# A change to a kernel

A Trainium2 kernel in Tile for eight cores. Each change is traced through the code before it is run; then its result is given, and at the end why.

## The inputs

From the reference program:

~~~python
D_MODEL = 1024
BATCH = 1
SEQ = 128
DEPTH = 2
DEC_BATCH = 1
DEC_SEQ = 512
PAST_LEN = 128
GRID_W = 64
POOL_WINDOWS = (2, 4, 8, 16)
POOL_GROUPS = 4
POOL_CH = D_MODEL // 16
POOL_WIDTH = POOL_GROUPS * POOL_CH
FNET_HEADS = 4
FNET_CH = D_MODEL // 16
FNET_WIDTH = FNET_HEADS * FNET_CH
ATTN_HEADS = 4
QK_DIM = D_MODEL // 16
V_DIM = 2 * QK_DIM
Q_WIDTH = ATTN_HEADS * 2 * QK_DIM
ATTN_WIDTH = ATTN_HEADS * V_DIM
IN_WIDTH = POOL_WIDTH + FNET_WIDTH + 2 * Q_WIDTH + ATTN_WIDTH
MIX_WIDTH = POOL_WIDTH + FNET_WIDTH + ATTN_WIDTH
IN_SPLITS = (POOL_WIDTH, POOL_WIDTH + FNET_WIDTH, POOL_WIDTH + FNET_WIDTH + Q_WIDTH, POOL_WIDTH + FNET_WIDTH + 2 * Q_WIDTH)
D_FF = 2816
N_MOD = 9
ROPE_BASE = 10000.0
ROPE_AXIS_DIM = QK_DIM // 2
Q_BLOCK = 128
ATTN_SCALE = QK_DIM ** -0.5
EPS = 1e-6
kernel_name = 'hybrid_pool_fourier_diffattn_prefix_step'
_drawn_inputs = setup_float32
def setup_float32(seed: int = 0) -> dict:
    key = jax.random.key(0)
    ks = jax.random.split(key, 25)
    def nrm(i, shape, s):
        return jax.random.normal(ks[i], shape, jnp.float32) * s
    return {
        'x_prompt': nrm(0, (BATCH, SEQ, D_MODEL), 1.0),
        'x_sample': nrm(1, (DEC_BATCH, DEC_SEQ, D_MODEL), 1.0),
        'cache_k': nrm(2, (DEC_BATCH, DEPTH, PAST_LEN, ATTN_HEADS, 2 * QK_DIM), 1.0),
        'cache_v': nrm(3, (DEC_BATCH, DEPTH, PAST_LEN, ATTN_HEADS, V_DIM), 1.0),
        'c': nrm(4, (DEC_BATCH, D_MODEL), 1.0),
        'c_ctx': nrm(5, (D_MODEL,), 1.0),
        'norm_g': 1.0 + nrm(6, (DEPTH, 3, D_MODEL), 0.1),
        'ada_w': nrm(7, (DEPTH, D_MODEL, N_MOD * D_MODEL), 0.5 * D_MODEL ** -0.5),
        'ada_b': nrm(8, (DEPTH, N_MOD * D_MODEL), 0.02),
        'ffn1_wi': nrm(9, (DEPTH, D_MODEL, 2 * D_FF), D_MODEL ** -0.5),
        'ffn1_wo': nrm(10, (DEPTH, D_FF, D_MODEL), D_FF ** -0.5),
        'ffn2_wi': nrm(11, (DEPTH, D_MODEL, 2 * D_FF), D_MODEL ** -0.5),
        'ffn2_wo': nrm(12, (DEPTH, D_FF, D_MODEL), D_FF ** -0.5),
        'w_in': nrm(13, (DEPTH, D_MODEL, IN_WIDTH), D_MODEL ** -0.5),
        'w_out': nrm(14, (DEPTH, MIX_WIDTH, D_MODEL), MIX_WIDTH ** -0.5),
        'q_norm_g': 1.0 + nrm(15, (DEPTH, QK_DIM), 0.1),
        'k_norm_g': 1.0 + nrm(16, (DEPTH, QK_DIM), 0.1),
        'lam_q1': nrm(17, (DEPTH, QK_DIM), 0.1),
        'lam_k1': nrm(18, (DEPTH, QK_DIM), 0.1),
        'lam_q2': nrm(19, (DEPTH, QK_DIM), 0.1),
        'lam_k2': nrm(20, (DEPTH, QK_DIM), 0.1),
        'attn_out_g': 1.0 + nrm(21, (DEPTH, V_DIM), 0.1),
        'pool_w': nrm(22, (DEPTH, POOL_GROUPS, POOL_CH, POOL_CH), POOL_CH ** -0.5),
        'pool_scale': 1.0 + nrm(23, (DEPTH, POOL_WIDTH), 0.1),
        'fnet_w': nrm(24, (DEPTH, FNET_HEADS, FNET_CH, FNET_CH), FNET_CH ** -0.5),
    }
def setup_float32(seed=0):
    import zlib
    import numpy as np
    out = dict(_drawn_inputs(seed))
    spreads = {}
    factors = {'q_norm_g': 5.733,
     'lam_q1': 8.0,
     'lam_k1': 7.757,
     'lam_q2': 2.868,
     'lam_k2': 8.0,
     'attn_out_g': 2.683,
     'pool_scale': 2.994}
    for name, (base, spread) in spreads.items():
        noise = np.random.default_rng([zlib.crc32(name.encode()), seed]).standard_normal(out[name].shape)
        drawn = base * np.exp(spread * noise) if base else spread * noise
        out[name] = jnp.asarray(drawn.astype(out[name].dtype))
    for name, factor in factors.items():
        out[name] = (out[name] * factor).astype(out[name].dtype)
    return out
def setup_inputs():
    return {k: jnp.asarray(v).astype(jnp.bfloat16) for k, v in setup_float32(0).items()}
~~~

## The kernel

This version passes the check below. Parts that the changes do not touch are left out, as marked.

~~~python
import math
import numpy as np
import ml_dtypes
import concourse.bass as bass
from concourse import mybir
from concourse.kernels.custom_comms.mesh import tile_mesh_allgather_device, tile_mesh_alltoall_device
BF = mybir.dt.bfloat16
F32 = mybir.dt.float32
ALU = mybir.AluOpType
ACTF = mybir.ActivationFunctionType
AX = mybir.AxisListType
GROUPS = [list(range(8))]
# ... lines 13 to 16 left out
EPS = 1e-6
SCALE = 64 ** -0.5
LAM_INIT = [0.8 - 0.6 * math.exp(-0.3 * l) for l in range(2)]
P_, S0, S1 = 0, 1, 2
STREAMS = [(512, 128, 1, 0), (0, 256, 2, 1), (256, 256, 2, 1)]
FT = [(0, 128), (128, 128), (256, 96)]
# ... lines 23 to 39 left out
def _tables():
# ... lines 41 to 68 left out
    for r in range(8):
        for L in (512, 128):
            if r < 4:
                m1, m2 = pool(L, (2, 4, 8, 16)[r]), np.zeros((L, L))
            else:
                m1, m2 = dft(L)
# ... lines 75 to 93 left out
    return dict(cos=_bf(cos), sin=_bf(sin), rotT=_bf(rot.T), big=_bf(big), small=_bf(small), ac=_bf(ac),
                mask=mask, sel=sel, blk=_bf(blk), ident=_bf(np.eye(128)))
def kernel(tc, ins, outs):
    nc = tc.nc
    V, S, P, T, SY = nc.vector, nc.scalar, nc.gpsimd, nc.tensor, nc.sync
# ... lines 99 to 102 left out
    with ExitStack() as es:
        wp = es.enter_context(tc.sbuf_pool(name="wp", bufs=1))
        ap = es.enter_context(tc.sbuf_pool(name="ap", bufs=2))
        pz = es.enter_context(tc.psum_pool(name="pz", bufs=2))
        py = es.enter_context(tc.psum_pool(name="py", bufs=2))
        pm = es.enter_context(tc.psum_pool(name="pm", bufs=2))
        es.enter_context(tc.manual_schedule(engines={ET.PE, ET.Activation, ET.DVE, ET.SP, ET.Pool}))
        def wt(shape, name, dt=BF):
            return wp.tile(shape, dt, name=name)
        def at(shape, name, dt=BF, bufs=None):
            return ap.tile(shape, dt, name=name) if bufs is None else ap.tile(shape, dt, name=name, bufs=bufs)
        def zt():
            return pz.tile([128, 2, 512], F32, name="zt")
        def yt(shape=(128, 512), dt=F32):
            return py.tile(list(shape), dt, name="yt")
        def mt(shape=(128, 512), dt=F32):
            return pm.tile(list(shape), dt, name="mt")
        def bcast(dst, src, pattern, stream):
            tile_mesh_allgather_device(tc, dst, src, pattern, replica_groups=GROUPS, stream=stream)
        last = [None]
        def mm(*a, **k):
            last[0] = T.matmul(*a, **k)
        def load(out, in_, gate=None):
            d = SY.dma_start(out=out, in_=in_)
            g = last[0] if gate is None else gate
            if g is not None and gate is not False:
# ... lines 129 to 134 stand in the diff
        adas = [[None] * 3 for _ in range(2)]
        def load_ada(l, g, gate=None):
            a, b = ADA[g]
            adas[l][g] = wp.tile([128, (b - a) * 128], BF, name=f"ada{g}")
            load(adas[l][g][:], ins["ada_w"][l, :, a * 128:b * 128], gate)
        load_ada(0, 0, False)
        ident = wt([128, 128], "ident")
        load(ident[:], con["ident"][:, :], False)
        xs_raw = wt([128, 4, 128], "xs_raw")
        xp_raw = wt([128, 128], "xp_raw")
        vec_raw = wt([12, 128], "vec_raw")
        load(xp_raw[:], ins["x_prompt"][0, :, :], False)
        load(vec_raw[0:6, :], ins["norm_g"][:, :, :].rearrange("l s f -> (l s) f"), False)
        adab_raw = [wt([72, 128], f"adab_raw{l}") for l in range(2)]
        load(adab_raw[0][:], ins["ada_b"][0, :].rearrange("(g p) -> g p", p=128), False)
        load(xs_raw[:], ins["x_sample"][0, :, :].rearrange("(t p) f -> p t f", p=128), False)
        wi, wo = {}, {}
        def load_wi(l, which, j, gate=None):
            if j == 0:
                wi[l, which] = wt([128, 8, 2, FC], f"wi{which}")
            src = ins[f"ffn{which}_wi"]
            load(wi[l, which][:, :, j, :], src[l, :, bass.ds(pid * FC + j * FF, FC)].rearrange("(k p) f -> p k f", p=128),
                 gate)
        def load_wo(l, which, gate=None):
            o = wt([128, 3, D], f"wo{which}")
            so = ins[f"ffn{which}_wo"]
# ... lines 161 to 167 stand in the diff
        V.memset(neghalf[:], -0.5)
        cond = wt([128, 2], "cond")
        S.activation(cond[:], cond_raw[:], ACTF.Silu)
        mods = [wt([128, 72, 2], f"mods{l}", F32) for l in range(2)]
        ownm = [wt([128, 9, 2], f"ownm{l}", F32) for l in range(2)]
        gmod = [wt([128, 3, 2], f"gmod{l}", F32) for l in range(2)]
        adab = [wt([128, 72], f"adab{l}", F32) for l in range(2)]
        vec = wt([128, 12], "vec", F32)
        adrc = {}
        def ada_mm(l, g):
            a, b = ADA[g]
            n = (b - a) * 2
            ps = mt((128, n))
            for i in range(b - a):
                mm(ps[:, 2 * i:2 * i + 2], adas[l][g][:, i * 128:(i + 1) * 128], cond[:], start=True, stop=True)
            part = at([128, n], f"adpart{g}", F32, bufs=1)
            r = V.tensor_copy(part[:], ps[:])
            rc = at([128, 8, n], f"adrecv{g}", F32, bufs=1)
            bcast(rc[:], part[:], "R p f -> S p R f", "ada")
            adrc[l, g] = rc
            return r
        def ada_post(l, g):
            a, b = ADA[g]
            rc = adrc[l, g]
            mv = mods[l][:, a:b, :]
            r = V.tensor_reduce(mv.rearrange("p g c -> p (g c)"), rc[:].rearrange("p r f -> p f r"), axis=AX.X, op=ALU.add)
            V.tensor_tensor(mv, mv, adab[l][:, a:b].unsqueeze(2).to_broadcast([128, b - a, 2]), op=ALU.add)
            m0, m1 = a // 8, b // 8
            V.tensor_copy(ownm[l][:, m0:m1, :].unsqueeze(2),
                          mv.rearrange("p (m k) c -> p m k c", k=8)[:, :, bass.ds(pid, 1), :])
            for s in range(3):
                if m0 <= 3 * s + 1 < m1:
                    V.scalar_tensor_tensor(gmod[l][:, s, :], ownm[l][:, 3 * s + 1, :], 1.0,
                                           vec[:, 3 * l + s:3 * l + s + 1].to_broadcast([128, 2]), op0=ALU.add, op1=ALU.mult)
                if s != 1 and m0 <= 3 * s + 2 < m1:
                    V.tensor_scalar(ownm[l][:, 3 * s + 2, 0:1], ownm[l][:, 3 * s + 2, 0:1], 0.25, None, op0=ALU.mult)
                    V.tensor_scalar(ownm[l][:, 3 * s + 2, 1:2], ownm[l][:, 3 * s + 2, 1:2], 0.5, None, op0=ALU.mult)
            return r
        xT = wt([128, 640], "xT", F32)
        HO = [2, 0, 0]
        hT = [wt([128, 8, HO[i] + n + 2 * t], f"hT{i}") for i, (_, n, t, _c) in enumerate(STREAMS)]
        yrecv = [wt([128, 8, n], f"yrecv{i}") for i, (_, n, t, _c) in enumerate(STREAMS)]
        msgs, sqs = [None] * 3, [None] * 3
        def norm_sq(ci):
            c0, n, t, c = STREAMS[ci]
            msgs[ci] = at([128, n + 2 * t], f"msg{ci}", bufs=1)
            sqs[ci] = at([128, n], f"sq{ci}", bufs=1)
            S.activation(sqs[ci][:], xT[:, c0:c0 + n], ACTF.Square)
        def norm_msg(l, s, ci):
            c0, n, t, c = STREAMS[ci]
            return V.tensor_scalar(msgs[ci][:, 0:n], xT[:, c0:c0 + n], gmod[l][:, s, c:c + 1], None, op0=ALU.mult)
        def norm_ss(ci):
            c0, n, t, c = STREAMS[ci]
            ps = mt((128, t))
            for i in range(t):
                mm(ps[:, i:i + 1], sqs[ci][:, i * 128:(i + 1) * 128], ones[:], start=True, stop=True)
            hl = msgs[ci][:, n:n + 2 * t].rearrange("p (t j) -> p t j", j=2)
            V.tensor_copy(hl[:, :, 0], ps[:])
            V.tensor_tensor(hl[:, :, 1], ps[:], hl[:, :, 0], op=ALU.subtract)
        def norm_send(l, s, ci):
            if ci == P_:
                V.tensor_copy(hT[P_][:, :, 0:2], mods[l][:, 24 * s:24 * s + 8, :])
            bcast(hT[ci][:, :, HO[ci]:], msgs[ci][:], "R p f -> S p R f", f"h{ci}")
        def norm_a(l, s, ci):
            norm_sq(ci)
            norm_msg(l, s, ci)
# ... lines 234 to 247 stand in the diff
            rb = at([128, t], f"rb{ci}")
            V.tensor_copy(rb[:], rs[:])
            ps = mt((128, n))
            for i in range(t):
                mm(ps[:, i * 128:(i + 1) * 128], rb[:, i:i + 1].to_broadcast([128, 128]), ident[:], start=True, stop=True)
            rT = at([128, width], f"rT{ci}", bufs=1)
# ... lines 254 to 270 stand in the diff
                g = at([128, n], f"g{ci}_{f}", bufs=1)
                if pr:
                    u = at([128, n], "gu", bufs=1)
                    V.tensor_scalar(u[0:fm], tt[0:fm, 0, :], cb[0:fm, f, 0, c:c + 1], None, op0=ALU.add)
                    th = at([128, n], "gth")
                    S.activation(th[0:fm], u[0:fm], ACTF.Tanh, scale=0.5)
                    v = at([128, n], "gv")
                    V.scalar_tensor_tensor(v[0:fm], tt[0:fm, 1, :], cb[0:fm, f, 1, c:c + 1], u[0:fm], op0=ALU.add, op1=ALU.mult)
                    def fin_():
                        V.scalar_tensor_tensor(g[0:fm], th[0:fm], 1.0, v[0:fm], op0=ALU.add, op1=ALU.mult)
                else:
                    sl = at([128, n], f"sl{ci}")
                    S.activation(sl[0:fm], tt[0:fm, 0, :], ACTF.Silu, bias=cb[0:fm, f, 0, c:c + 1])
                    def fin_():
                        V.scalar_tensor_tensor(g[0:fm], tt[0:fm, 1, :], cb[0:fm, f, 1, c:c + 1], sl[0:fm], op0=ALU.add,
# ... lines 286 to 334 stand in the diff
        def residual(l, s, ci, y):
            c0, n, t, c = STREAMS[ci]
            dst = fin[ci][:] if l == 1 and s == 2 else xT[:, c0:c0 + n]
            V.scalar_tensor_tensor(dst, y, ownm[l][:, 3 * s + 2, c:c + 1], xT[:, c0:c0 + n], op0=ALU.mult, op1=ALU.add)
        def recv(l, s, ci):
            c0, n, t, c = STREAMS[ci]
            r = yrecv[ci]
            V.tensor_tensor(r[:, 0:4, :], r[:, 0:4, :], r[:, 4:8, :], op=ALU.add)
            V.tensor_tensor(r[:, 0:2, :], r[:, 0:2, :], r[:, 2:4, :], op=ALU.add)
            u1 = at([128, n], f"u1_{ci}", F32, bufs=1)
            V.tensor_tensor(u1[:], r[:, 0, :], r[:, 1, :], op=ALU.add)
            residual(l, s, ci, u1[:])
        def final(ci):
            c0, n, t, c = STREAMS[ci]
            tm = at([128, t, 128], f"tm{ci}", bufs=1)
            ps = mt((128, t, 128), BF)
            for i in range(t):
                T.transpose(ps[:, i, :], fin[ci][:, i * 128:(i + 1) * 128], ident[:])
            V.tensor_copy(tm[:], ps[:])
            full = ap.tile([128, t, 8, 128], BF, name=f"full{ci}", tag=f"snd{ci}", bufs=1)
            bcast(full[:], tm[:], "R p t f -> S p t R f", f"h{ci}")
            fv = full[:].rearrange("p t r f -> p t (r f)")
            if ci == P_:
# ... lines 358 to 361 left out
        def load_win(l):
            a = wt([128, 8, 2, 128], "wqk_")
            b = wt([128, 8, 192], "wvu_")
            win = ins["w_in"]
            def cols(first, n, scale, sh=0):
                base = ((pid >> 1) & 3) * scale + first if sh else pid * scale + first
                return win[l, :, bass.ds(base, n)].rearrange("(k p) f -> p k f", p=128)
            load(a[:, :, 1, :], cols(1024, 128, 128, 1))
            load(a[:, :, 0, :], cols(512, 128, 128, 1))
            load(b[:, :, 0:128], cols(1536, 128, 128, 1))
            load(b[:, :, 128:192], cols(0, 64, 64))
            wqk[l], wvu[l] = a, b
        def load_small(l):
            kraw[l] = wt([128, 128], "kraw_")
            vraw[l] = wt([128, 128], "vraw_")
            load(kraw[l][:], ins["cache_k"][0, l, :, 0, :])
            load(vraw[l][:], ins["cache_v"][0, l, :, 0, :])
# ... lines 379 to 381 left out
            load(polw[l][:], ins["pool_w"][l, bass.ds(pid & 3, 1), :, :].rearrange("o c d -> (o c) d"))
            load(fnew[l][:], ins["fnet_w"][l, bass.ds(pid & 3, 1), :, :].rearrange("o c d -> (o c) d"))
            load(pscl[l][:], ins["pool_scale"][l, bass.ds((pid & 3) * 64, 64)].rearrange("(p o) -> p o", o=1))
        def load_wout(l):
# ... lines 386 to 401 left out
        def load_tabs():
            load(rotT[:], con["rotT"][:, :])
            load(blk[:], con["blk"][:, :])
            load(ac[:], own("ac"))
            load(mask[:], own("mask"))
            load(sel[:], own("sel"))
            load(small[:], own("small"))
        def load_lam():
# ... lines 410 to 414 left out
        def prep_lam_a():
# ... lines 416 to 418 left out
        def prep_lam_b():
# ... lines 420 to 426 left out
        def prep_sin():
# ... lines 428 to 431 left out
        def prep_mix(l):
            kT = wt([128, 640], "kT_")
            vv = wt([128, 5, 192], "vv_")
            tp = mt((128, 128), BF)
# ... lines 436 to 449 left out
            sc = wt([64, 1], "sc_", F32)
# ... lines 451 to 456 left out
        def prep_cos(l):
# ... lines 458 to 462 left out
        def prep_cvu(l):
# ... lines 464 to 473 left out
        def mix_in(l, ci):
# ... lines 475 to 477 left out
            pr = ci == P_
            off = HO[ci]
            rs, _ = rstd_a(ci)
# ... lines 481 to 498 left out
            rT = rstd_b(ci, rs, w)
# ... lines 500 to 513 left out
            z2 = yt((128, t, 192))
# ... lines 515 to 517 left out
            nt = t + 1
# ... lines 519 to 525 left out
            for i in range(t):
                dst = mc["vP"][:] if pr else mc["vv"][:, 1 + (ci - 1) * 2 + i, :]
# ... lines 528 to 530 left out
            for i in range(nt):
                for a in range(2):
                    mm(px[a * 64:a * 64 + 64, i * 128:(i + 1) * 128], rr[:, i, a:a + 1].to_broadcast([128, 64]), ident[:],
                       start=True, stop=True)
            qn = at([128, w], "hn_qn")
            V.scalar_tensor_tensor(qn[:, 0:n], tq[:, 0:n], cb[:, 0, c:c + 1], px[:, 0:n], op0=ALU.add, op1=ALU.mult)
            V.scalar_tensor_tensor(qn[:, n:w], tq[:, n:w], cb[:, 1, c:c + 1], px[:, n:w], op0=ALU.add, op1=ALU.mult)
            if pr:
                V.tensor_scalar(mc["kP"][:], qn[:, 0:n], mc["kg"], None, op0=ALU.mult)
                V.tensor_scalar(mc["q"][:, 256:320], qn[:, bass.ds(half * 64 + 128, 64)], mc["qg"][:], None, op0=ALU.mult)
                yield
                return
            yield
            rp = mt((128, w))
            mm(rp[:, 0:n], mc["rk"][:], qn[:, 0:n], start=True, stop=True)
            mm(rp[:, n:w], mc["rq"][:], qn[:, n:w], start=True, stop=True)
            m1 = at([128, w], "hn_m1", bufs=1)
            V.tensor_tensor(m1[:], qn[:], coskq[:, ci - 1, :], op=ALU.mult)
            m2 = at([128, w], "hn_m2", bufs=1)
            V.tensor_tensor(m2[:], rp[:], sinkq[:, ci - 1, :], op=ALU.mult)
            k0 = 128 + (ci - 1) * 256
            V.tensor_tensor(mc["kT"][:, k0:k0 + 256], m1[:, 0:n], m2[:, 0:n], op=ALU.add)
            q0 = (ci - 1) * 128
            V.tensor_tensor(mc["q"][:, q0:q0 + 128], m1[:, n:w], m2[:, n:w], op=ALU.add)
            yield
        urecv = wt([64, 8, 640], "urecv")
        orecv = wt([128, 8, 320], "orecv")
        def umix(l, pr):
            mc = mixc[l]
            n = 128 if pr else 512
            ps = yt()
            for j in range(2):
                if pr:
                    mm(ps[j * 64:j * 64 + 64, 0:128], mc["vP"][:, 128:192], small[:, j * 128:(j + 1) * 128], start=True,
                       stop=True)
                else:
                    for i in range(4):
                        mm(ps[j * 64:j * 64 + 64, :], mc["vv"][:, 1 + i, 128:192], big[:, i, j * 512:(j + 1) * 512],
                           start=i == 0, stop=i == 3)
            st = at([128, n], f"ust{n}", bufs=1)
            S.activation(st[:], ps[:, 0:n], ACTF.Copy)
            yield
            ps = yt()
            mm(ps[0:64, 0:n], mc["ast"][:], st[:], start=True, stop=True)
            um = at([64, n], f"um{n}", bufs=1)
            S.activation(um[:], ps[0:64, 0:n], ACTF.Copy, scale=mc["sc"][:])
            bcast(urecv[:, :, 512:640] if pr else urecv[:, :, 0:512], um[:], "R p f -> S p R f", "mu")
            yield
        def attend(l, q0, m, pr):
            mc = mixc[l]
            kT, q = mc["kP"] if pr else mc["kT"], mc["q"]
            nk = 128 if pr else 640
# ... lines 583 to 612 stand in the diff
                v = mc["vP"][:, 0:128] if pr else mc["vv"][:, i, 0:128]
                mm(po[0:m, 0:128], wT[:, i * m:(i + 1) * m], v, start=i == 0, stop=i == nt - 1)
# ... lines 615 to 622 stand in the diff
            on = at([128, 128], f"on{tag}")
            V.tensor_scalar(on[0:m], po[0:m, 0:128], rr[0:m], None, op0=ALU.mult)
            yield
            tp = mt((128, 128), BF)
            T.transpose(tp[:, 0:m], on[0:m, :], ident[0:m, 0:m])
            om = at([128, m], f"om{tag}")
            V.tensor_scalar(om[:], tp[:, 0:m], mc["og"][:], None, op0=ALU.mult)
            bcast(orecv[:, :, q0:q0 + m], om[:], "R p f -> S p R f", "mo")
            yield
        def newcache(l):
            mc = mixc[l]
            tp = mt((128, 128), BF)
            T.transpose(tp[:], mc["kP"][:], ident[:])
            kv = at([128, 128], "kv", bufs=1)
            V.tensor_scalar(kv[:], tp[:], sel[:, 0:1], None, op0=ALU.mult)
            V.scalar_tensor_tensor(kv[:], mc["vP"][:, 0:128], sel[:, 1:2], kv[:], op0=ALU.mult, op1=ALU.add)
            kr = wt([128, 8, 128], f"kvrecv{l}")
            bcast(kr[:], kv[:], "R p f -> S p R f", "kv")
            return kr
        def store_cache(l, kr):
            v = kr[:].rearrange("p (h s) f -> p h s f", s=2)
            SY.dma_start(out=outs[2][0, l, :, :, :], in_=v[:, :, 0, :])
            SY.dma_start(out=outs[3][0, l, :, :, :], in_=v[:, :, 1, :])
        def mix_out(l, ci):
            c0, n, t, c = STREAMS[ci]
# ... lines 648 to 658 stand in the diff
                    f()
        def nx(g):
# ... lines 661 to 700 stand in the diff
            V.tensor_copy(vec[:, 6:12], tp[:, 6:12])
            tp = mt((128, 72), BF)
            T.transpose(tp[:], adab_raw[1][:], ident[0:72, 0:72])
            V.tensor_copy(adab[1][:], tp[:])
        def load_rope():
            load(cosT[:], con["cos"][:, :])
# ... lines 707 to 764 stand in the diff
            next(us)
# ... lines 766 to 823 stand in the diff
~~~

## The check

Each version is built for the chip and then run in the instruction-level simulator with its race detector on. The run must end, and the outputs must be finite and agree with the reference within bounds. A version can fail by a data race, a semaphore race, a deadlock, NaN or inf, wrong values, a read of memory that it has not written, or a refusal by the build. The simulator fills memory that was never written with NaN and refuses most reads of bytes that still belong to an earlier tile. Tile gives a tile its slot at its first write; tiles of one tag take their slots in the order in which the code first writes them, while other ready work may be reordered; a deadlock over slots is found when the kernel is built.

## Change 1, to the kernel above

~~~diff
--- before.py
+++ after.py
@@ -129,6 +129,9 @@
                 tc.add_manual_dep(d.ins, g.ins.name,
                                   mybir.DependencyInfo(mybir.DependencyClass.Sync, mybir.DependencyReason.DATA),
                                   reason="load order")
+        warm = wt([128, 1], "warm")
+        V.memset(warm[:], 0.0)
+        S.activation(warm[:], warm[:], ACTF.Silu)
         cond_raw = wt([128, 2], "cond_raw")
         S.dma_start(out=cond_raw[:, 0:1], in_=ins["c_ctx"][:].rearrange("(p o) -> p o", o=1))
         S.dma_start(out=cond_raw[:, 1:2], in_=ins["c"][:, :].rearrange("o p -> p o"))
@@ -161,7 +164,6 @@
             load(o[:, 0:2, :], so[l, 0:256, :].rearrange("(k p) f -> p k f", p=128), gate)
             load(o[0:96, 2, :], so[l, 256:352, :], gate)
             wo[l, which] = o
-        load_wi(0, 1, 0, False)
         ones = wt([128, 1], "ones")
         V.memset(ones[:], 1.0)
         neghalf = wt([128, 16], "neghalf", F32)
@@ -234,14 +236,26 @@
         def norm_b(l, s, ci):
             norm_ss(ci)
             norm_send(l, s, ci)
-        def rstd_a(ci):
+        def newton(out, x, shape):
+            I32 = mybir.dt.int32
+            sh, a = at(shape, "nw_s", I32), at(shape, "nw_a", F32)
+            V.tensor_scalar(sh[:], x[:].bitcast(I32), 1, None, op0=ALU.logical_shift_right)
+            V.tensor_scalar(out[:].bitcast(I32), sh[:], -1, 0x5F3759DF, op0=ALU.mult, op1=ALU.add)
+            for _ in range(2):
+                V.scalar_tensor_tensor(a[:], out[:], -0.5, out[:], op0=ALU.mult, op1=ALU.mult)
+                V.tensor_tensor(a[:], a[:], x[:], op=ALU.mult)
+                V.scalar_tensor_tensor(out[:], a[:], 1.5, out[:], op0=ALU.add, op1=ALU.mult)
+        def rstd_a(ci, dve=False):
             _, n, t, _c = STREAMS[ci]
             ss = at([128, t], f"ss{ci}", F32)
             r = V.tensor_reduce(ss[:], hT[ci][:, :, HO[ci] + n:].rearrange("p r (t j) -> p t r j", j=2), axis=AX.XY,
                                 op=ALU.add)
             V.tensor_scalar(ss[:], ss[:], 1.0 / D, EPS, op0=ALU.mult, op1=ALU.add)
             rs = at([128, t], f"rs{ci}", F32)
-            P.tensor_tensor(rs[:], ss[:], neghalf[:, 0:t], op=ALU.pow)
+            if dve:
+                newton(rs, ss, [128, t])
+            else:
+                P.tensor_tensor(rs[:], ss[:], neghalf[:, 0:t], op=ALU.pow)
             return rs, r
         def rstd_b(ci, rs, width):
             _, n, t, _c = STREAMS[ci]
@@ -254,17 +268,17 @@
             S.activation(rT[:, 0:n], ps[:], ACTF.Copy)
             return rT
         cbs = {}
-        def ffn(l, s, ci):
+        def ffn(l, s, ci, first=False):
             c0, n, t, c = STREAMS[ci]
             which = 1 if s == 0 else 2
-            w, o = wi[l, which], wo[l, which]
+            w = wi[l, which]
             h = hT[ci]
             pr = ci == P_
             off = HO[ci]
             if pr:
                 cbs[l, s] = wt([128, 3, 2, 2], f"cb{which}", F32)
             cb = cbs[l, s]
-            rs, _ = rstd_a(ci)
+            rs, _ = rstd_a(ci, first)
             rT = None
             gs, pend = [], []
             def gate(f, fm, tt):
@@ -286,49 +300,82 @@
                                                op1=ALU.mult)
                 gs.append(g)
                 pend.append(fin_)
-            for f, (f0, fm) in enumerate(FT):
-                z = zt()
-                for j in range(2):
-                    for k in range(8):
-                        mm(z[0:fm, j, 0:off + n], w[:, k, j, f0:f0 + fm], h[:, k, 0:off + n], start=k == 0, stop=k == 7)
-                if f == 0:
-                    rT = rstd_b(ci, rs, n)
+            def wi_mm(z, j, f):
+                f0, fm = FT[f]
+                for k in range(8):
+                    mm(z[0:fm, j, 0:off + n], w[:, k, j, f0:f0 + fm], h[:, k, 0:off + n], start=k == 0, stop=k == 7)
+            def consume(f, z):
+                f0, fm = FT[f]
+                if f:
+                    pend[f - 1]()
                 if pr:
                     V.tensor_copy(cb[0:fm, f, :, :], z[0:fm, :, 0:2])
                 tt = at([128, 2, n], f"tt{ci}")
                 V.tensor_tensor(tt[0:fm], z[0:fm, :, off:off + n], rT[0:fm, 0:n].unsqueeze(1).to_broadcast([fm, 2, n]),
                                 op=ALU.mult)
                 gate(f, fm, tt)
-                if f:
-                    pend[f - 1]()
-                if f < 2:
-                    yield
+            if first:
+                z = zt()
+                zs = [z[:, :, f * 130:(f + 1) * 130] for f in range(3)]
+                for j in range(2):
+                    for f in range(3):
+                        wi_mm(zs[f], j, f)
+                    if j == 0:
+                        rT = rstd_b(ci, rs, n)
+                        yield
+                for f in range(3):
+                    consume(f, zs[f])
+                yield
+            elif pr:
+                z0 = zt()
+                for j in range(2):
+                    wi_mm(z0, j, 0)
+                yield
+                z1 = zt()
+                for j in range(2):
+                    wi_mm(z1, j, 1)
+                rT = rstd_b(ci, rs, n)
+                consume(0, z0)
+                consume(1, z1)
+                yield
+                z2 = zt()
+                for j in range(2):
+                    wi_mm(z2, j, 2)
+                consume(2, z2)
+            else:
+                for f in range(3):
+                    z = zt()
+                    for j in range(2):
+                        wi_mm(z, j, f)
+                    if f == 0:
+                        rT = rstd_b(ci, rs, n)
+                    consume(f, z)
+                    if f < 2:
+                        yield
             pend[2]()
             yield
             snd = ap.tile([128, 8, n], BF, name=f"snd{ci}", tag=f"snd{ci}", bufs=1)
             nd = 512 // n
-            pair = [yt(), yt()]
-            def yb(dst, d, fs, i):
-                for f in fs:
-                    f0, fm = FT[f]
-                    mm(dst, o[0:fm, f, d * 128:(d + 1) * 128], gs[f][0:fm, :], start=f == 0 and i == 0,
-                       stop=f == 2 and i == nd - 1)
+            banks = [yt()[:], yt()[:]]
+            if not pr:
+                z = zt()
+                banks += [z[:, 0, :], z[:, 1, :]]
+            def yb(b, fs):
+                for i in range(nd):
+                    d = b * nd + i
+                    for f in fs:
+                        f0, fm = FT[f]
+                        mm(banks[b][:, i * n:(i + 1) * n], wo[l, which][0:fm, f, d * 128:(d + 1) * 128], gs[f][0:fm, :],
+                           start=f == 0 and i == 0, stop=f == 2 and i == nd - 1)
+            for b in range(len(banks)):
+                yb(b, (0, 1))
+            yield
+            for b in range(len(banks)):
+                yb(b, (2,))
             for b in range(2):
-                for i in range(nd):
-                    yb(pair[b][:, i * n:(i + 1) * n], b * nd + i, (0, 1), i)
-            for b in range(2):
-                for i in range(nd):
-                    yb(pair[b][:, i * n:(i + 1) * n], b * nd + i, (2,), i)
-                S.activation(snd[:, b * nd:(b + 1) * nd, :].rearrange("p d f -> p (d f)"), pair[b][:], ACTF.Copy)
-            yield
-            if nd < 4:
-                z = zt()
-                for b in range(2):
-                    for i in range(nd):
-                        yb(z[:, b, i * n:(i + 1) * n], (2 + b) * nd + i, (0, 1, 2), i)
-                    S.activation(snd[:, (2 + b) * nd:(3 + b) * nd, :].rearrange("p d f -> p (d f)"), z[:, b, :], ACTF.Copy)
-                    if b == 0:
-                        yield
+                S.activation(snd[:, b * nd:(b + 1) * nd, :].rearrange("p d f -> p (d f)"), banks[b], ACTF.Copy)
+            if not pr:
+                V.tensor_copy(snd[:, 4:8, :].rearrange("p d f -> p (d f)"), z[:].rearrange("p a b -> p (a b)"))
             tile_mesh_alltoall_device(tc, yrecv[ci][:], snd[:], "R p S f -> S p R f", replica_groups=GROUPS, stream=f"h{ci}")
             yield
         fin = [wt([128, n], f"fin{i}") for i, (_, n, t, _c) in enumerate(STREAMS)]
@@ -583,30 +630,38 @@
             nt = nk // 128
             tag = "p" if pr else "s"
             prs, sums = [], at([128, 2], f"sums{tag}", F32)
-            scs = []
             for c in range(2):
                 sc = zt()[:].rearrange("p a b -> p (a b)")
                 for a in range(0, nk, 512):
                     b = min(a + 512, nk)
                     mm(sc[0:m, a:b], q[c * 64:c * 64 + 64, q0:q0 + m], kT[c * 64:c * 64 + 64, a:b], start=True, stop=True)
-                scs.append(sc)
-            for c in range(2):
                 mx = at([128, 1], f"mx{tag}{c}", F32)
-                V.tensor_reduce(mx[0:m], scs[c][0:m, 0:nk], axis=AX.X, op=ALU.max, negate=True)
+                V.tensor_reduce(mx[0:m], sc[0:m, 0:nk], axis=AX.X, op=ALU.max, negate=True)
                 pb = at([128, nk], f"pr{tag}{c}")
-                S.activation(pb[0:m], scs[c][0:m, 0:nk], ACTF.Exp, bias=mx[0:m], accum_out=sums[0:m, c:c + 1])
+                S.activation(pb[0:m], sc[0:m, 0:nk], ACTF.Exp, bias=mx[0:m], accum_out=sums[0:m, c:c + 1])
                 prs.append(pb)
-            yield
+                yield
             k = at([128, 1], f"kf{tag}", F32)
             V.reciprocal(k[0:m], sums[0:m, 1:2])
             V.scalar_tensor_tensor(k[0:m], k[0:m], neglam[0:m, l:l + 1], sums[0:m, 0:1], op0=ALU.mult, op1=ALU.mult)
-            w = at([128, nk], f"w{tag}")
-            V.scalar_tensor_tensor(w[0:m], prs[1][0:m], k[0:m], prs[0][0:m], op0=ALU.mult, op1=ALU.add)
-            wps = mt((128, nt * m), BF)
+            dg = at([128, 2, 128], f"dg{tag}")
+            kd = at([128, 128], f"kd{tag}", F32, bufs=1)
+            V.tensor_scalar(kd[0:m, 0:m], ident[0:m, 0:m], k[0:m], None, op0=ALU.mult)
+            V.tensor_copy(dg[0:m, 0, 0:m], kd[0:m, 0:m])
+            V.tensor_tensor(dg[0:m, 1, 0:m], kd[0:m, 0:m], dg[0:m, 0, 0:m], op=ALU.subtract)
+            s2 = at([128, 1], f"s2{tag}", F32)
+            V.scalar_tensor_tensor(s2[0:m], sums[0:m, 0:1], EPS, sums[0:m, 0:1], op0=ALU.mult, op1=ALU.mult)
+            yield
+            wps = zt()[:].rearrange("p a b -> p (a b)")
             for i in range(nt):
-                T.transpose(wps[:, i * m:(i + 1) * m], w[0:m, i * 128:(i + 1) * 128], ident[0:m, 0:m])
+                for j in range(3):
+                    mm(wps[:, i * m:(i + 1) * m], prs[min(j, 1)][0:m, i * 128:(i + 1) * 128],
+                       ident[0:m, 0:m] if j == 0 else dg[0:m, j - 1, 0:m], start=j == 0, stop=j == 2)
             wT = at([128, nt * m], f"wT{tag}")
-            S.activation(wT[:], wps[:], ACTF.Copy)
+            if q0 == 0:
+                V.tensor_copy(wT[:], wps[:, 0:nt * m])
+            else:
+                S.activation(wT[:], wps[:, 0:nt * m], ACTF.Copy)
             yield
             po = yt()
             for i in range(nt):
@@ -615,8 +670,7 @@
             osq = at([128, 128], f"osq{tag}")
             ss = at([128, 1], f"oss{tag}", F32)
             S.activation(osq[0:m], po[0:m, 0:128], ACTF.Square, accum_out=ss[0:m])
-            s2 = at([128, 1], f"s2{tag}", F32)
-            V.scalar_tensor_tensor(s2[0:m], sums[0:m, 0:1], EPS, sums[0:m, 0:1], op0=ALU.mult, op1=ALU.mult)
+            yield
             V.scalar_tensor_tensor(ss[0:m], ss[0:m], 1.0 / 128, s2[0:m], op0=ALU.mult, op1=ALU.add)
             rr = at([128, 1], f"orr{tag}", F32)
             P.tensor_tensor(rr[0:m], ss[0:m], neghalf[0:m, 0:1], op=ALU.pow)
@@ -648,11 +702,13 @@
             y = yt()
             for r in range(8):
                 mm(y[:, 0:n], wuo[l][:, r, :], urecv[:, r, c0:c0 + n], start=r == 0, stop=False)
+            yield
             q0 = {P_: 256, S0: 0, S1: 128}[ci]
             for h in range(4):
                 mm(y[:, 0:n].rearrange("p (s j) -> p s j", s=2), woo[l][:, h, :], orecv[:, 2 * h:2 * h + 2, q0:q0 + n // 2],
                    start=False, stop=h == 3)
             residual(l, 1, ci, y[:, 0:n])
+            yield
         def drive(gen, hooks):
             for i, _ in enumerate(gen):
                 for f in hooks.get(i, ()):
@@ -661,40 +717,44 @@
             return lambda: next(g, None)
         def L(f, *a):
             return lambda: f(*a)
-        for t in range(5):
-            t = (t + 4) % 5
+        def run(g):
+            for _ in g:
+                pass
+        def xpose(t):
             tp = mt((128, 128), BF)
             T.transpose(tp[:], xs_raw[:, t, :] if t < 4 else xp_raw[:], ident[:])
             V.tensor_copy(xT[:, t * 128:(t + 1) * 128], tp[:])
-            if t == 4:
-                norm_sq(P_)
-                tp = mt((128, 6), BF)
-                T.transpose(tp[:], vec_raw[0:6, :], ident[0:6, 0:6])
-                V.tensor_copy(vec[:, 0:6], tp[:])
-                g0 = ada_mm(0, 0)
-                norm_ss(P_)
-                tp = mt((128, 72), BF)
-                T.transpose(tp[:], adab_raw[0][:], ident[0:72, 0:72])
-                V.tensor_copy(adab[0][:], tp[:])
-        load_wi(0, 1, 1, g0)
+        xpose(4)
+        tp = mt((128, 6), BF)
+        T.transpose(tp[:], vec_raw[0:6, :], ident[0:6, 0:6])
+        V.tensor_copy(vec[:, 0:6], tp[:])
+        tp = mt((128, 72), BF)
+        T.transpose(tp[:], adab_raw[0][:], ident[0:72, 0:72])
+        V.tensor_copy(adab[0][:], tp[:])
+        norm_sq(P_)
+        g0 = ada_mm(0, 0)
+        load_wi(0, 1, 0, g0)
+        norm_ss(P_)
+        for t in range(4):
+            xpose(t)
         norm_sq(S0)
         norm_sq(S1)
+        ada_post(0, 0)
+        g1 = norm_msg(0, 0, P_)
+        norm_send(0, 0, P_)
+        load_wi(0, 1, 1, g1)
+        norm_msg(0, 0, S0)
         norm_ss(S0)
+        norm_send(0, 0, S0)
+        norm_msg(0, 0, S1)
         norm_ss(S1)
-        g1 = ada_post(0, 0)
-        load_wo(0, 1, g1)
-        norm_msg(0, 0, P_)
-        norm_send(0, 0, P_)
-        norm_msg(0, 0, S0)
-        norm_send(0, 0, S0)
-        g2 = norm_msg(0, 0, S1)
         norm_send(0, 0, S1)
-        load_ada(0, 1, g2)
-        for j, nm in enumerate(("q_norm_g", "k_norm_g")):
-            for hlf in range(2):
-                load(vec_raw[6 + 2 * j:8 + 2 * j, hlf * 64:hlf * 64 + 64], ins[nm][:, :], g2)
-        load(vec_raw[10:12, :], ins["attn_out_g"][:, :], g2)
-        load(adab_raw[1][:], ins["ada_b"][1, :].rearrange("(g p) -> g p", p=128), g2)
+        def load_vecs():
+            for j, nm in enumerate(("q_norm_g", "k_norm_g")):
+                for hlf in range(2):
+                    load(vec_raw[6 + 2 * j:8 + 2 * j, hlf * 64:hlf * 64 + 64], ins[nm][:, :])
+            load(vec_raw[10:12, :], ins["attn_out_g"][:, :])
+            load(adab_raw[1][:], ins["ada_b"][1, :].rearrange("(g p) -> g p", p=128))
         def prep_vec():
             tp = mt((128, 12), BF)
             T.transpose(tp[:], vec_raw[:], ident[0:12, 0:12])
@@ -707,58 +767,68 @@
             load(sinT[:], con["sin"][:, :])
         def load_big():
             load(big[:], own("big"))
-        drive(ffn(0, 0, P_), {3: [load_tabs]})
+        f0 = ffn(0, 0, P_, True)
+        next(f0)
+        load_wo(0, 1)
+        next(f0)
+        load_ada(0, 1)
+        run(f0)
+        load_vecs()
+        load_tabs()
         drive(ffn(0, 0, S0), {
-            0: [L(load_win, 0)],
-            1: [L(ada_mm, 0, 1), L(load_small, 0)],
-            2: [load_rope, load_lam, L(load_ada, 0, 2)],
-            3: [L(ada_post, 0, 1), L(recv, 0, 0, P_), L(norm_a, 0, 1, P_), load_big],
-            4: [L(norm_b, 0, 1, P_), L(load_wout, 0)],
-            5: [prep_vec, L(prep_mix, 0), prep_sin, L(prep_cos, 0), L(prep_cvu, 0)],
+            0: [L(ada_mm, 0, 1), L(load_win, 0)],
+            1: [L(ada_post, 0, 1), L(recv, 0, 0, P_), L(norm_a, 0, 1, P_), L(load_small, 0), load_rope],
+            2: [L(norm_b, 0, 1, P_), load_lam, load_big, prep_vec],
+            3: [L(load_ada, 0, 2), L(load_wout, 0)],
+            4: [L(prep_mix, 0), prep_sin, L(prep_cos, 0), L(prep_cvu, 0)],
         })
         for l in range(2):
             mp = mix_in(l, P_)
             up = umix(l, True)
             apn = attend(l, 256, 64, True)
             hooks = {
-                0: [],
-                1: [L(recv, l, 0, S0), L(norm_a, l, 1, S0)],
-                2: [L(norm_b, l, 1, S0), nx(mp), nx(mp)],
-                3: [nx(mp), nx(up)],
-                4: [nx(mp), nx(up), nx(apn)],
-                5: [nx(apn)],
+                0: [L(recv, l, 0, S0), L(norm_a, l, 1, S0), nx(mp)],
+                1: [nx(mp)],
+                2: [L(norm_b, l, 1, S0), nx(mp), nx(up), nx(up)],
+                3: [nx(apn), nx(apn)],
+                4: [nx(apn)],
             }
             if l == 0:
-                hooks[0] += [L(ada_mm, 0, 2), L(load_wi, 0, 2, 0)]
-                hooks[1] += [L(load_wi, 0, 2, 1), prep_lam_a]
+                hooks[0] += [L(load_wi, 0, 2, 0)]
+                hooks[1] += [L(ada_mm, 0, 2), L(load_wi, 0, 2, 1), prep_lam_a]
                 hooks[2] += [L(load_wo, 0, 2), L(ada_post, 0, 2)]
+                hooks[3].insert(0, prep_lam_b)
                 hooks[3] += [L(load_ada, 1, 0)]
-                hooks[4].insert(0, prep_lam_b)
             drive(ffn(l, 0, S1), hooks)
-            next(apn, None)
             m0 = mix_in(l, S0)
             next(m0)
-            if l == 0:
-                load_wi(1, 1, 0)
+            next(apn)
+            next(m0)
+            next(apn)
+            next(apn)
+            next(m0)
             next(apn, None)
-            next(m0)
-            mix_out(l, P_)
-            norm_a(l, 2, P_)
-            next(m0)
-            norm_b(l, 2, P_)
+            mo = mix_out(l, P_)
+            next(mo)
             recv(l, 0, S1)
             norm_a(l, 1, S1)
             next(m0)
+            next(mo)
+            norm_a(l, 2, P_)
+            norm_b(l, 1, S1)
+            norm_b(l, 2, P_)
             kr = newcache(l)
-            hk = {0: [L(norm_b, l, 1, S1)]}
             if l == 0:
-                hk[2] = [L(load_wi, 1, 1, 1)]
-                hk[1] = [L(ada_mm, 1, 0)]
+                load_wi(1, 1, 0)
+                ada_mm(1, 0)
+            hk = {}
+            if l == 0:
+                hk[1] = [L(load_wi, 1, 1, 1)]
+                hk[2] = [L(ada_post, 1, 0)]
             drive(ffn(l, 2, P_), hk)
             m1 = mix_in(l, S1)
             next(m1)
             if l == 0:
-                ada_post(1, 0)
                 load_wo(1, 1)
             next(m1)
             us = umix(l, False)
@@ -766,58 +836,68 @@
             recv(l, 2, P_)
             if l == 0:
                 norm_a(1, 0, P_)
-                next(m1)
+            next(m1)
+            next(us)
+            next(m1)
+            a0, a1 = attend(l, 0, 128, False), attend(l, 128, 128, False)
+            next(a0)
+            next(a0)
+            if l == 0:
                 norm_b(1, 0, P_)
             else:
-                next(m1)
                 final(P_)
-            next(m1)
-            next(us)
-            store_cache(l, kr)
-            a0, a1 = attend(l, 0, 128, False), attend(l, 128, 128, False)
+            next(a1)
+            next(a0)
+            next(a1)
             next(a0)
             next(a0)
             next(a1)
             next(a0)
             next(a1)
             next(a0)
-            next(a1)
+            store_cache(l, kr)
+            x0, x1 = mix_out(l, S0), mix_out(l, S1)
+            hk = {0: [nx(a1)], 1: [nx(a1), nx(a1), nx(x0)]}
+            tail = [nx(x0), L(norm_a, l, 2, S0), L(norm_b, l, 2, S0), nx(x1), nx(x1), L(norm_a, l, 2, S1),
+                    L(norm_b, l, 2, S1)]
             if l == 0:
-                drive(ffn(1, 0, P_), {1: [nx(a1)]})
-            next(a1, None)
-            mix_out(l, S0)
-            norm_a(l, 2, S0)
-            norm_b(l, 2, S0)
-            mix_out(l, S1)
-            norm_a(l, 2, S1)
-            norm_b(l, 2, S1)
+                drive(ffn(1, 0, P_), {0: [nx(a1)], 1: [nx(a1), nx(a1), nx(x0)], 2: tail[:2], 3: tail[2:3]})
+                tail = tail[3:]
+            else:
+                next(a1)
+                next(a1)
+                next(a1)
+                next(x0)
+            for f in tail:
+                f()
             if l == 0:
                 drive(ffn(0, 2, S0), {
                     0: [L(load_ada, 1, 1), L(load_win, 1)],
-                    1: [L(recv, 1, 0, P_)] if False else [],
-                    2: [L(load_ada, 1, 2), L(load_small, 1), L(load_wout, 1)],
+                    1: [L(load_ada, 1, 2), L(load_small, 1)],
+                    2: [L(load_wout, 1)],
                     3: [L(ada_mm, 1, 1)],
                     4: [],
-                    5: [L(ada_post, 1, 1), L(ada_mm, 1, 2)],
                 })
                 drive(ffn(0, 2, S1), {
-                    0: [L(recv, 1, 0, P_), L(norm_a, 1, 1, P_)],
-                    1: [L(norm_b, 1, 1, P_), L(recv, 0, 2, S0), L(norm_a, 1, 0, S0)],
-                    2: [L(norm_b, 1, 0, S0), L(ada_post, 1, 2)],
-                    4: [L(prep_mix, 1), L(prep_cos, 1)],
-                    5: [L(prep_cvu, 1)],
+                    0: [L(ada_post, 1, 1), L(recv, 0, 2, S0), L(norm_a, 1, 0, S0)],
+                    1: [L(recv, 1, 0, P_), L(norm_a, 1, 1, P_)],
+                    2: [L(norm_b, 1, 0, S0), L(norm_b, 1, 1, P_)],
+                    3: [L(ada_mm, 1, 2)],
+                    4: [],
                 })
                 load_wi(1, 2, 0)
                 drive(ffn(1, 0, S0), {
-                    0: [L(load_wi, 1, 2, 1)],
-                    1: [L(recv, 0, 2, S1), L(norm_a, 1, 0, S1)],
+                    0: [L(recv, 0, 2, S1), L(norm_a, 1, 0, S1), L(load_wi, 1, 2, 1)],
+                    1: [L(ada_post, 1, 2)],
                     2: [L(norm_b, 1, 0, S1), L(load_wo, 1, 2)],
+                    3: [L(prep_mix, 1)],
+                    4: [L(prep_cos, 1), L(prep_cvu, 1)],
                 })
             else:
                 drive(ffn(1, 2, S0), {})
                 drive(ffn(1, 2, S1), {
-                    1: [L(recv, 1, 2, S0)],
-                    2: [L(final, S0)],
+                    0: [L(recv, 1, 2, S0)],
+                    1: [L(final, S0)],
                 })
                 recv(1, 2, S1)
                 final(S1)
~~~

### Trace

1. Hunks in order.
 - Top: a new `warm` tile, a memset and a Silu. `load_wi(0, 1, 0, False)` is removed.
 - `newton` on VectorE with tags `nw_s`, `nw_a`. `rstd_a` takes `dve`.
 - `ffn`: `wi_mm` and `consume` give three paths (first, prompt, sample) over tag `zt`. The output part holds `banks` (two `yt`, plus one `zt` for samples) across a yield.
 - `attend`: one score tile at a time, a transpose by three matmuls into `zt`, tiles `dg` and `kd`, more yields.
 - `mix_out` becomes a generator with two yields.
 - The driver: prologue, hooks and `next` counts are reordered.

2. Warm: `V.memset(warm[:], 0.0)` precedes the in-place Silu, so nothing unwritten is read. No other line reads `warm`.

3. Prologue: who writes wi1 before use? `load_wi(0, 1, 0, g0)` creates the tile at j=0, and `load_wi(0, 1, 1, g1)` fills j=1. Both stand before `next(f0)`. g0 is the VectorE copy in `ada_mm(0, 0)` and g1 the `norm_msg` result. Neither needs a later SP load, because ada0, ident, xp_raw, vec_raw, adab_raw and xs_raw are loaded ahead. `norm_sq(P_)` creates `msgs[0]` before `norm_ss` and `norm_msg` write disjoint columns of it. `load_wo(0, 1)` comes after the first `next(f0)`, but `wo[l, which]` is now looked up inside `yb`, so no KeyError.

4. Newton: shift right by 1 on int32, then times -1 plus 0x5F3759DF. The Trainium skill says the VectorE computes arithmetic in fp32, exact only below 2^24. Here the values are near 2^30, so rounding is about 64 units of a 2^23 mantissa, a relative 1e-5 in a first guess that is itself off by 3%. The two steps `(a + 1.5) * out` with a = -0.5·out²·x leave about 5e-6. The shift alone is a bit operation. The values are accurate enough.

5. First path: `zs[f] = z[:, :, f*130:(f+1)*130]`, ends 130, 260, 390, below 512 columns of a bank. Does the start flag of f=1 harm f=0 in the same bank j? The skill says a first matmul clears bits of the whole bank but not data. Group f=0 has run all eight k by then and accumulates no more, so its sums stand. Reads come only in `consume`, after j=1.

6. Prompt path: z0 stays live over yield 0, then z1 is taken: two `zt`, the pool's limit. `consume(0, z0)` and `consume(1, z1)` read both before z2. In the one drive with a hook 0, `ffn(1, 0, P_)`, hook 0 runs `nx(a1)`, a1's fifth advance, which takes `po` from `yt` and no `zt`. No third live tile.

7. `consume` runs `pend[f-1]()` before allocating `tt`. For samples `fin_` reads the previous `tt`, still within two buffers. `u` has one buffer; its readers th and v are issued in the same `gate` call. `rT` is a closure variable set before the first `consume` on each path.

8. Output: prompt n=128, nd=4, two banks, d = 0..7. Sample n=256, nd=2, four banks, d = 0..7. In each bank i=0,f=0 starts; i=1,f=0 finds clear bits and overwrites; then f=1 and f=2 add. Interleaved hooks write other banks. `snd` is complete.

9. Yield 3 now holds both `yt` and, for samples, one `zt`. Does a hook 3 need a third `yt`? `ffn(0,0,S0)`: loads only. `ffn(l,0,S1)`: `nx(apn)` twice, score tiles from `zt`, each read before the yield, one slot free. Also `prep_lam_b`, whose body is left out. `ffn(0,2,S0)` and `ffn(0,2,S1)`: `ada_mm`, which uses `mt`. `ffn(1,0,P_)`: `norm_b`, `mt`. `ffn(1,0,S0)`: `prep_mix(1)`, whose printed tile is `mt`; the rest is left out. No printed line takes a third.

10. `mix_in` advances: the prompt gets three (hooks 0, 1, 2) where it had four. The sample streams have four, and the prompt returns one yield earlier, after `mc["q"]` is written, so three suffice if the earlier version's four completed the sample streams, as passing required. Slots between steps: the old code took two `yt` for `pair` while mp stood after step 2, so step 2 leaves no live `yt`; `po` of apn fits there. What step 1 keeps in `zt` is left out; the new `z` and `wps` need one slot free.

11. `attend` counts: apn has two advances at hook 3, one at hook 4, then four more, seven in all. a0 has seven before `store_cache`. a1 has four, then one at hook 0 and two at hook 1, or three when l=1. All yields are met and both broadcasts are issued before the second `nx(x0)`, which reads `orecv`. `prep_lam_b` is inserted before apn, ahead of the third advance that reads `neglam`.

12. Transpose: out = pr0ᵀ·I + pr1ᵀ·hi + pr1ᵀ·lo, with hi and lo the parts of k on the diagonal. Regions i·m for m=128: 0..512 in one bank, i=4 at 512..640 in the next; none crosses. `kd` and `dg` are written on [0:m] before being read. `kd` has one buffer and a0's use ends within its step. Space: `w` gave back 2·(1280+256) = 3072 bytes; `dg` 2048 and `kd` 1024 take 3072.

13. `mix_out`: y is live from the first to the second advance. For P_, between them run recv, `norm_a` and m0's last step, whose `rp` is `mt`. For x0 with l=0, from hook 1 to hook 2, and `banks` are written only after hook 2. Residual runs before the second yield, so `norm_a(l, 2, ci)` sees new xT.

14. Reused buffers: yrecv[S0] for `ffn(1,0,S0)` needs `recv(0,2,S0)`, done at hook 0 of `ffn(0,2,S1)`. yrecv[S1] needs `recv(0,2,S1)`, done at hook 0 of `ffn(1,0,S0)`. hT[S0] is rewritten at hook 2 of `ffn(0,2,S1)`, after S0's matmuls. `ada_post(1,1)` precedes `recv(1,0,P_)`, and `ada_post(1,2)` precedes every use in layer 1's second half. wi1, wo1, wqk_ and wuo reloads all follow their last readers in program order. Tile orders these accesses.

15. Hook numbers: every ffn path has five yields (0 to 4), and no hook dictionary has key 5 any more, so no step is silently dropped.

16. Weighing: no certain fault appears. The riskiest new accesses are the two `yt` and one `zt` held over yield 3. They are closed by the printed hooks using `mt` or a transient `zt`, with the hidden bodies of `prep_lam_b`, `prep_mix` and `mix_in` step 1 as the residue. If it fails, a slot deadlock is the likeliest form. Forecast: it passes.

Verdict before the run: it passes the check (chance of passing: 77 in 100).

### Result

The version passed the check.

## Why change 1 passed

A near version deadlocked:

~~~text
concourse.bass_interp.DeadlockException: Deadlock detected!
Tile yt_956 (needed by I-957, InstMatmult from kernel.py::124) is waiting for a slot of tag 'yt' (without tag= or offset=, a tile's tag is its name) of pool 'py' (bufs=2); all of that tag's slots are held by yt_934, yt_935.
If the tiles on a line above must be live at the same time, raise bufs= for their tag or give some of them another tag.
Core 0, ins I-959, InstActivation from kernel.py::624 deadlocked waiting for instruction I-957, InstMatmult from kernel.py::124 to complete in instruction I-959
[cut]
~~~

From that version to this one:

~~~diff
--- before.py
+++ after.py
@@ -165,5 +165,4 @@
             load(o[0:96, 2, :], so[l, 256:352, :], gate)
             wo[l, which] = o
-        load_wi(0, 1, 0, False)
         ones = wt([128, 1], "ones")
         V.memset(ones[:], 1.0)
@@ -791,6 +790,6 @@
                 0: [L(recv, l, 0, S0), L(norm_a, l, 1, S0), nx(mp)],
                 1: [nx(mp)],
-                2: [L(norm_b, l, 1, S0), nx(mp), nx(up), nx(mp)],
-                3: [nx(up), nx(apn), nx(apn)],
+                2: [L(norm_b, l, 1, S0), nx(mp), nx(up), nx(up)],
+                3: [nx(apn), nx(apn)],
                 4: [nx(apn)],
             }
@@ -868,4 +867,5 @@
                 next(a1)
                 next(a1)
+                next(a1)
                 next(x0)
             for f in tail:
@@ -873,5 +873,5 @@
             if l == 0:
                 drive(ffn(0, 2, S0), {
-                    0: [L(recv, 1, 0, P_), L(load_ada, 1, 1), L(load_win, 1)],
+                    0: [L(load_ada, 1, 1), L(load_win, 1)],
                     1: [L(load_ada, 1, 2), L(load_small, 1)],
                     2: [L(load_wout, 1)],
@@ -881,5 +881,5 @@
                 drive(ffn(0, 2, S1), {
                     0: [L(ada_post, 1, 1), L(recv, 0, 2, S0), L(norm_a, 1, 0, S0)],
-                    1: [L(norm_a, 1, 1, P_)],
+                    1: [L(recv, 1, 0, P_), L(norm_a, 1, 1, P_)],
                     2: [L(norm_b, 1, 0, S0), L(norm_b, 1, 1, P_)],
                     3: [L(ada_mm, 1, 2)],
~~~

The easiest place to break was the output part of `ffn`. `banks = [yt()[:], yt()[:]]` asks for two tiles of the pool `py` (`bufs=2`). The matmuls of `yb(b, (0, 1))` write them first and so take both slots, the generator yields for the fourth time, and only afterwards do the `(2,)` matmuls and the Copy activations finish with them. So whatever runs at hook 3 must not take a `yt`.

The near version put `nx(up)` there: `3: [nx(up), nx(apn), nx(apn)]`. That is the second advance of `umix(l, True)`, which does `ps = yt()` and a matmul. Its message fits: `yt_956` waits while `yt_934` and `yt_935` hold every slot. The holders bear consecutive numbers, as the two `yt()` calls of `banks` give. By the diff's line numbers, kernel.py::624 of the near version is the Copy into `um`, and 956 to 959 match its `ps`, matmul, `um` and activation in order. The holders' remaining work comes later in the program than the matmul that waits for them.

The passing version has `2: [L(norm_b, l, 1, S0), nx(mp), nx(up), nx(up)]` and `3: [nx(apn), nx(apn)]`. Both `umix` tiles come before `banks`, and each is read by an activation before its yield. The two `apn` advances take score tiles from `zt`, whose second slot is free beside z.

The deciding rule, slots given at first write and two per tag, with PE held to the written order by `manual_schedule`, comes from the check's text, `bufs=2` and the `manual_schedule` line in the code, and the message.

On a chip. No chip run of this version is shown, and a pass in the simulator leaves that open.

The trace in hindsight. Step 9 decided it: it asked whether hook 3 needs a third `yt` while both banks are held, which is the near version's fault. Step 16 also named a slot deadlock as the likeliest failure. Step 9 leaned on the left-out bodies of `prep_lam_b` and `prep_mix`, and step 10 on the left-out parts of `mix_in`; the pass shows that those take no slot the schedule cannot give, and that three advances of the prompt's `mix_in` are enough. Step 4's estimate for `newton` stands within the check's bounds. Step 9 did not say that `umix` had been kept out of hook 3, though its list of that hook leaves out only a load, `load_ada(1, 0)`, which takes no `yt`.

To carry over. When a generator is changed to hold all slots of a PSUM tag across a yield, and `manual_schedule` holds the engines to the written order, list every hook run at that yield and check that none writes a new tile of that tag before the held tiles' last readers.
